# A change to a kernel

A Trainium2 kernel in raw Bass. Each change is traced through the code before it is run; then its result is given, and at the end why.

## The inputs

From the reference program:

~~~python
D_MODEL = 1024
BATCH = 1
SEQ = 256
DEPTH = 2
F32 = jnp.float32
RMS_EPS = 1e-6
NEG = -1e30
N_ATTN_HEADS = 8
ATTN_HEAD_DIM = 64
ATTN_WIDTH = N_ATTN_HEADS * ATTN_HEAD_DIM
REL_BUCKETS = 32
REL_MAX_DIST = 1024
SSD_HEADS = 24
SSD_HEAD_DIM = 64
SSD_INNER = SSD_HEADS * SSD_HEAD_DIM
SSD_GROUPS = 4
SSD_STATE = 128
SSD_CONV = 4
SSD_CHUNK = 128
SSD_XBC = SSD_INNER + 2 * SSD_GROUPS * SSD_STATE
SWA_KV_HEADS = 2
SWA_WINDOW = 128
SWA_BLOCK = 128
GDN_HEADS = 12
GDN_HEAD_DIM = 128
GDN_INNER = GDN_HEADS * GDN_HEAD_DIM
GDN_CONV = 4
GDN_CHUNK = 64
MOBA_BLOCK = 256
MOBA_TOPK = 3
MOBA_QBLOCK = 128
FFN_DIM = 2816
FFN_CONV = 3
MIX_WIDTH = SSD_INNER + ATTN_WIDTH
AB_SIZES = (SSD_INNER, SSD_XBC, SSD_HEADS, ATTN_WIDTH, SWA_KV_HEADS * ATTN_HEAD_DIM, SWA_KV_HEADS * ATTN_HEAD_DIM)
AB_COLS = sum(AB_SIZES)
AB_SPLITS = tuple(int(v) for v in np.cumsum(AB_SIZES)[:-1])
CD_COLS = sum(CD_SIZES)
CD_SPLITS = tuple(int(v) for v in np.cumsum(CD_SIZES)[:-1])
~~~

The reference program's inputs, by name, type and shape:

~~~text
x: float32 [1, 256, 1024]
c: float32 [1, 1024]
rel_bias: float32 [32, 8]
norm_w: float32 [2, 4, 1024]
ada_w: float32 [2, 1024, 6144]
ada_b: float32 [2, 6144]
ab_w_in: float32 [1, 1024, 4888]
ab_w_out: float32 [1, 2048, 1024]
ssd_conv_w: float32 [1, 4, 2560]
ssd_conv_b: float32 [1, 2560]
ssd_dt_bias: float32 [1, 24]
ssd_a_log: float32 [1, 24]
ssd_d: float32 [1, 24]
ssd_norm_w: float32 [1, 1536]
swa_sinks: float32 [1, 8]
cd_w_in: float32 [1, 1024, 7704]
cd_w_out: float32 [1, 2048, 1024]
gdn_conv_w: float32 [1, 4, 4608]
gdn_dt_bias: float32 [1, 12]
gdn_a_log: float32 [1, 12]
gdn_norm_w: float32 [1, 128]
ffn_w_up: float32 [2, 1024, 5632]
ffn_conv_w: float32 [2, 3, 5632]
ffn_conv_b: float32 [2, 5632]
ffn_w_down: float32 [2, 2816, 1024]
~~~

## The kernel

This version passes the check below. Parts that the changes do not touch are left out, as marked.

~~~python
from contextlib import ExitStack
import numpy as np
import concourse.bass as bass
from concourse import mybir
F32 = mybir.dt.float32
F32R = mybir.dt.float32r
ACT = mybir.ActivationFunctionType
ALU = mybir.AluOpType
AX = mybir.AxisListType
ds = bass.ds
P = 128
D_MODEL, SEQ = 1024, 256
# ... lines 13 to 86 left out
def build(nc, w_dram, ada_dram, x_dram, prm_dram, row_dram, cst_dram, bucket_dram, rel_dram, scratch, out_dram):
    with ExitStack() as ctx:
        sem = lambda name: ctx.enter_context(nc.semaphore(name))
# ... lines 90 to 101 left out
        KB = 1024
# ... lines 103 to 161 left out
        lmat = sb("lmat", [P, 2, 4, P], at=arena + 64 * KB)
# ... lines 163 to 171 left out
        k_tok = sb("k_tok", [P, NB, GH, GD], at=arena + 36 * KB)
        attn_t = sb("attn_t", [P, NS, GC], at=arena + 60 * KB)
        state = sb("state", [P, GH, GD], at=arena + 72 * KB)
        dec = sb("dec", [P, NS, GC], at=at_lo + 12 * KB)
        sys_t = sb("sys_t", [P, NS, GC], at=arena + 72 * KB)
        inv = sb("inv", [P, NS, GC], at=at_hi + 12 * KB)
        step_y = sb("step_y", [P, NS, GC], at=at_hi)
        inv_t = sb("inv_t", [P, NS, GC], at=at_lo + 12 * KB)
        off = sb("off", [P, NS, GC], at=arena + 66 * KB)
        egc = sb("egc", [P, NS, P], at=extra)
        q_sq = sb("q_sq", [P, 3, 2, SEQ], at=at_hi + 8 * KB)
        k_junk = sb("k_junk", [P, 4, GD], at=at_hi)
        resid = sb("resid", [P, 2, 2, 4, GD], at=at_hi)
        v_new = sb("v_new", [P, 2, 3, 4, GD], at=at_lo)
        o_tok = sb("o_tok", [P, NB, GH, GD], at=extra)
        o_sq = sb("o_sq", [P, 3, 4, GD], at=at_hi + 8 * KB)
        o_t = sb("o_t", [P, 3, 4, P], at=arena)
        PB = [ctx.enter_context(nc.psum_tensor(f"proj{i}", [P, 512], F32)) for i in range(4)]
        AB = [ctx.enter_context(nc.psum_tensor(f"acc{i}", [P, 512], F32)) for i in range(4)]
        BANKS = PB + AB
        ada_ps = AB[3]
        def C(name, a=0, n=None, p0=0, p1=P):
            n = n or 128
            return cst[p0:p1, CST[name] + a:CST[name] + a + n]
        EPS = cst[:, CST["eps"]:CST["eps"] + 1]
        acc = lambda k: AB[k // 2][:, (k % 2) * SEQ:(k % 2 + 1) * SEQ]
        y_bank = lambda a, b: AB[2 * b + a]
        tile_at = lambda k: 18 + k if k < 4 else k - 4
        in_landed = [sem(f"in_landed{i}") for i in range(5)]
        bias_vec_stored, hankel_landed, out_stored = sem("bias_vec_stored"), sem("hankel_landed"), sem("out_stored")
        w_landed = [sem(f"w_landed{i}") for i in range(4)]
        ada_landed = [sem(f"ada_landed{i}") for i in range(8)]
        w_rounded, w_split, w_used = sem("w_rounded"), sem("w_split"), sem("w_used")
        ada_rows_mm, ada_copied = sem("ada_rows_mm"), sem("ada_copied")
        ada_terms, ada_added, mods_read = sem("ada_terms"), sem("ada_added"), sem("mods_read")
        act_step, dve_step = sem("act_step"), sem("dve_step")
        rel_ones, prm_turned, prm_ready, c_ready = (sem(n) for n in ("rel_ones", "prm_turned", "prm_ready", "c_ready"))
        vec_mm, vec_copied, hankel_mm, bias_ready = (sem(n) for n in ("vec_mm", "vec_copied", "hankel_mm", "bias_ready"))
        gain_made, g_spread, g_copied = (sem(n) for n in ("gain_made", "g_spread", "g_copied"))
        y_first, y_sqd, y_part, y_root, y_scaled, x_ready = (
            sem(n) for n in ("y_first", "y_sqd", "y_part", "y_root", "y_scaled", "x_ready"))
        x_sq, x_part, x_root, x_diag, x_turned, h_plain, h_scaled, h_rounded, h_ready = (
            sem(n) for n in ("x_sq", "x_part", "x_root", "x_diag", "x_turned", "h_plain", "h_scaled", "h_rounded", "h_ready"))
        z_silu = sem("z_silu")
        dt_read, conv_first, conv_taps, conv_done = (sem(n) for n in ("dt_read", "conv_first", "conv_taps", "conv_done"))
        copied = sem("copied")
        dt_copied, dt_turned, v0_copied, v0_turned = (sem(n) for n in ("dt_copied", "dt_turned", "v0_copied", "v0_turned"))
        up_first, up_taps, gelu_done, prod_done, g_rounded, g_ready = (
            sem(n) for n in ("up_first", "up_taps", "gelu_done", "prod_done", "g_rounded", "g_ready"))
        s_scored, s_biased, s_max, s_exp, s_norm = (sem(n) for n in ("s_scored", "s_biased", "s_max", "s_exp", "s_norm"))
        s_turned, s_copied, s_out, s_rounded, s_ready = (
            sem(n) for n in ("s_turned", "s_copied", "s_out", "s_rounded", "s_ready"))
# ... lines 224 to 231 stand in the diff
            sem(n) for n in ("q_sqd", "q_summed", "q_read", "k_sqd", "k_root", "k_scaled"))
        v_turned, v_copied, k_turned, k_copied = (sem(n) for n in ("v_turned", "v_copied", "k_turned", "k_copied"))
        g_cum_mm, g_cum, g_tail, g_tot = (sem(n) for n in ("gdn_cum_mm", "gdn_cum", "gdn_tail", "gdn_total"))
        g_decay_mm, g_diff, g_decay, g_gram_mm, g_gram = (
            sem(n) for n in ("gdn_decay_mm", "gdn_diff", "gdn_decay", "gdn_gram_mm", "gdn_gram"))
        i_off, i_y_mm, i_y, i_z_mm, i_zt_mm, i_inv = (
            sem(n) for n in ("inv_off", "inv_y_mm", "inv_y", "inv_z_mm", "inv_zt_mm", "inv_done"))
        g_scaled = sem("gdn_scaled")
        c_ks_mm, c_resid, c_tr_mm, c_vnew, c_o_mm, c_o, c_u_mm, c_state = (
            sem(n) for n in ("scan_ks_mm", "scan_resid", "scan_tr_mm", "scan_vnew", "scan_o_mm", "scan_o", "scan_u_mm", "scan_state"))
        o_ms = sem("o_ms")
        zeroed, resid_zeroed = sem("zeroed"), sem("resid_zeroed")
        o_sqd, o_root, o_scaled, o_turned, o_mixed, o_rounded = (
            sem(n) for n in ("o_sqd", "o_root", "o_scaled", "o_turned", "o_mixed", "o_rounded"))
        o_split = sem("o_split")
        freed = {}
        totals = {}
        for name, (n0, cnt) in PARTS.items():
            key = {"dt": (dt_read, 1), "conv": (conv_taps, 3), "up": (up_taps, 2)}.get(name[:-1], (copied, 1))
            if name[:-1] in ("out", "down"):
                continue
            for n in range(n0, n0 + cnt):
                at = totals.get(name[:-1] if key[1] > 1 else str(key[0]), 0) + key[1]
                totals[name[:-1] if key[1] > 1 else str(key[0])] = at
                freed[n] = (key[0], at, key[1])
        def bank_id(n):
            name = next(q for q, (n0, cnt) in PARTS.items() if n0 <= n < n0 + cnt)
            if name == "z1":
                return 6 if n >= PARTS["z1"][0] + 4 else 1
            return n % 4 if name[:-1] in ("dt", "conv", "up") else n % 2
        banks = {n: BANKS[bank_id(n)] for n in freed}
        before = {n: max((m for m in freed if m < n and bank_id(m) == bank_id(n)), default=None) for n in freed}
        def units(e, name, step):
            cnt = PARTS[name][1]
            for k in range(min(4, cnt)):
                step(k, 0, k)
            span = 8 if name[:-1] == "down" else 4
            groups = 0 if name[:-1] == "out" else 1 if name[:-1] == "down" else max(cnt - 4, 0) // span
            if groups > 0:
                with e.Fori(0, groups) as g:
                    i = g * (span // 4)
                    for j in range(4, 4 + span):
                        step(4 * i + j, i, j)
            for k in range(min(4, cnt) + span * groups, cnt):
                step(k, 0, k)
        def w_half(n, a):
            s = (2 * n + a) % 4
            return w_hi[:, s], w_lo[:, s], raw[:, n % 4, 4 * a:4 * a + 4]
        def ada_slots(m, count=1):
            units_ = next(q for q in ADA_RINGS if m in q)
            size = ADA_RINGS[units_]
            ring = ada_long if size == 8 else ada_out1 if size == 6 else ada_ssd if units_[0] == 36 else ada_mid if m in ADA_MID else ada_first
            return ring[:, m % size:m % size + count], size
        quad_rows = lambda i: (PB[2 - i % 2] if i < 4 else PB[3] if i > 6 else PB[2] if i == 5 else AB[3])[:, P * (i % 2 + 1):P * (i % 2 + 2)]
        ada_buffer = lambda p: (ada_pairs if 72 <= ADA_GROUPS[p][0] < 92 else ada_sum)[:, p % 2]
        ada_group = lambda m: next(p for p, q in enumerate(ADA_GROUPS) if m in q)
        names = {}
        def S(name, a=0, n=48, p0=0, p1=P):
            names.setdefault(name, len(names))
            assert len(names) <= 34
            return small[p0:p1, names[name], a:a + n]
        NORM_AT = {"y_ms": 0, "y_part": 4, "y_rms": 6, "y_inv": 8, "x_ms": 10, "x_rms": 12, "x_inv": 14, "root_table": 16, "x_part": 17}
        M = lambda name, a, n: S("norm", NORM_AT[name] + a, n)
        def bc(ap, *shape):
            return ap.broadcast_to(list(shape))
        def one(ap):
            return ap.rearrange("p (a t) -> p a t", a=1)
        last_copy = {q: freed[PARTS[q][0] + PARTS[q][1] - 1][1] for q in ("k0", "v0", "z0", "k1", "v1", "z1")}
        O_BANK = (AB[3], PB[2])
        Y_BANK = (AB[2], AB[3], PB[2])
        POSTS = ("out0", "down0", "out1", "down1")
        G_BANKS = ((PB[0], PB[1]), (PB[1], PB[3]), (PB[0], PB[3]), (PB[1], PB[3]))
        G_ROWS = (g_low, g_low, g_high, g_low)
        ADA_BANK = {"down0": PB[0], "q1": PB[3], "k1": PB[3],
                    "v1": PB[3], "out1": PB[1], "down1": PB[2]}
        ADA_AFTER = {("down0", 20): 68, ("q1", 3): 72,
                     ("k1", 1): 74, ("k1", 3): 76, ("v1", 1): 78, ("down1", 3): 92, ("down1", 4): 94}
        for k in (5, 7, 9, 11, 13, 14):
            ADA_AFTER["out1", k] = 80 + k // 2 * 2 - 4
        ADA_AFTER["out1", 14] = 90
        for k in range(5, 20, 4):
            ADA_AFTER["down0", k] = 52 + k - 5
        def k_tail(name, k):
            if name == "out1":
                return not 2 <= k < 14
            count = {"down0": 20}.get(name, 4)
            return k >= count if isinstance(k, int) else count <= 4
        V_BANK = (PB[0], PB[1])
        OUT_STEPS = [(g, b) for g in range(GH // 4) for b in range(NB)]
        GRAM_BANK = (AB[0], AB[1], AB[3], PB[3], PB[0], PB[3])
        SCAN_O = (PB[1], AB[0], AB[1])
        row_half = lambda c: slice(c % 2 * GC, c % 2 * GC + GC)
        SCAN = [(c, g) for c in range(SEQ // GC) for g in range(GH // 4)]
        block = ctx.enter_context(nc.Block())
        @block.sync
        def _(sp):
            def load_w(n, i=0):
                if n >= 4:
                    sp.wait_ge(w_split, 8 * i + 2 * n - 6)
                sp.dma_start(raw[:, n % 4].rearrange("p (o a) b -> p o (a b)", o=1),
                             w_dram[:, ds(4 * i + n, 1), :]).then_inc(w_landed[n % 4], 16)
            def load_ada(m):
                slot, size = ada_slots(m)
                if 24 <= m < 36:
                    sp.wait_ge(ada_rows_mm, m // 4 - 1)
                elif any(m in q and m - size in q for q in ADA_RINGS) and not 16 <= m < 24:
                    if m - size in ADA_SUMMED:
                        sp.wait_ge(ada_terms, 8 * ada_group(m - size) + 8)
                    else:
                        sp.wait_ge(ada_rows_mm, (m - size) // 4 + 1)
                sp.dma_start(slot.rearrange("p o a b -> p o (a b)"), ada_dram[:, m:m + 1, :]).then_inc(ada_landed[m % 8], 16)
            def stream(n0, end):
                if end - n0 >= 4:
                    with sp.Fori(0, (end - n0) // 4) as i:
                        for j in range(4):
                            load_w(n0 + j, i)
                for n in range(n0 + (end - n0) // 4 * 4, end):
                    load_w(n)
            def hankel_load(v):
                src = bass.AP(tensor=scratch.tensor, offset=v * 384, ap=[[1, P], [768, AH], [1, SEQ]])
                sp.dma_start(hankels[v][:, :, :], src).then_inc(hankel_landed, 16)
            sp.dma_start(prm_rows[:, :, :], prm_dram).then_inc(in_landed[0], 16)
            sp.dma_start(cst[:, :], cst_dram).then_inc(in_landed[1], 16)
            for m in range(4):
                load_ada(m)
            sp.dma_start(x[:, :, :], x_dram).then_inc(in_landed[2], 16)
            for m in range(4, 8):
                load_ada(m)
            sp.dma_start(rows[:, :], row_dram.broadcast_to([P, ROW_COLS])).then_inc(in_landed[3], 16)
            sp.dma_start(bucket[0:33, :, :], bucket_dram).then_inc(in_landed[4], 16)
            sp.dma_start(rel[0:32, :], rel_dram).then_inc(in_landed[4], 16)
            for m in range(8, 16):
                load_ada(m)
            for n in range(4):
                load_w(n)
            sp.wait_ge(vec_copied, 1)
            sp.dma_start(scratch, bias_vec[0:AH, :, :]).then_inc(bias_vec_stored, 16)
            sp.wait_ge(bias_vec_stored, 16)
            hankel_load(0)
            n_q0, n_z0, n_out0, n_up0, n_down0, n_q1, n_out1, n_up1 = (
                PARTS[q][0] for q in ("q0", "z0", "out0", "up0", "down0", "q1", "out1", "up1"))
            stream(4, n_q0 + 2)
            for k in range(4):
                load_w(n_q0 + 2 + k)
                load_ada(16 + k)
            load_w(n_z0)
            load_w(n_z0 + 1)
            sp.wait_ge(hankel_mm, 1)
# ... lines 380 to 434 left out
        def _(pe):
# ... lines 436 to 577 left out
            def bias_tiles(layer):
                pe.wait_ge(hankel_landed, 16 * (layer + 1))
                for q in range(4):
                    last = mm(AB[q][:, :], C("reverse"), hankels[layer][:, 2 * q:2 * q + 2, :])
                last.then_inc(hankel_mm, 1)
            def attention(layer):
# ... lines 584 to 589 left out
                for h in range(AH):
# ... lines 591 to 594 left out
                    mm(AB[h % 3][:, 0:SEQ], q_[:, P:2 * P], k_[:, 0:SEQ])
                    mm(AB[h % 3][:, SEQ:SEQ + P], q_[:, 0:P], k_[:, 0:P]).then_inc(s_scored, 1)
# ... lines 597 to 628 left out
                for h in range(AH):
# ... lines 630 to 632 left out
                    for b in range(3):
                        last = pe.transpose(AB[h % 3][:, b * P:b * P + P], scores[:, h, b * P:b * P + P], C("ident"))
# ... lines 635 to 651 left out
            def ssd_outputs(n):
                b, h0 = n // 6, 4 * (n % 6)
                pe.wait_ge(d_mmat, n + 1)
                if n >= 3:
                    pe.wait_ge(d_y, n - 2)
                for q in range(4):
                    h = h0 + q
# ... lines 659 to 663 left out
                last.then_inc(d_y_mm, 1)
            def ssd():
                pe.wait_ge(conv_done, XBC_T)
                def item(m):
                    if m >= 4:
                        pe.wait_ge(d_item, m - 3)
                    return AB[m % 4]
# ... lines 671 to 695 left out
                def decay_rows(n):
                    b, h0 = n // 6, 4 * (n % 6)
                    if n >= 2:
                        pe.wait_ge(d_decay, n - 1)
                    for q in range(4):
                        col = S("da", 24 * b + h0 + q, 1)
                        last = mm(AB[n % 2][:, q * P:q * P + P], bc(col, P, P), C("triu"))
                    last.then_inc(d_decay_mm, 1)
# ... lines 704 to 716 left out
                pe.wait_ge(d_y, 12)
# ... lines 718 to 752 left out
            def turn_keys(n):
# ... lines 754 to 758 left out
                for q in range(4):
                    b, h = (4 * n + q) // GH, (4 * n + q) % GH
                    last = pe.transpose(AB[n % 4][:, q * P:q * P + P], conv1[:, 12 + h, b * P:b * P + P], C("ident"))
                last.then_inc(k_turned, 1)
            def turn_values(n):
# ... lines 764 to 768 left out
                for q in range(4):
                    b, h = (4 * n + q) // GH, (4 * n + q) % GH
                    last = pe.transpose(AB[(n + 2) % 4][:, q * P:q * P + P], conv1[:, 24 + h, b * P:b * P + P], C("ident"))
# ... lines 772 to 778 left out
            def decays(n):
# ... lines 780 to 783 left out
                for q in range(4):
                    last = mm(AB[n % 4][:, q * P:q * P + P], bc(S("da", 4 * n + q, 1), P, P), C("triu_chunk"))
# ... lines 786 to 962 left out
        def _(act):
# ... lines 964 to 982 left out
            def stream(name, before=None, after=None, some=None):
                n0, cnt = PARTS[name]
                def step(k, i, j):
                    n = n0 + j
                    if name in POSTS:
# ... lines 988 to 991 left out
                        if isinstance(k, int) and k == (11 if cnt == MIX_T else 17):
                            gain_rows(POSTS.index(name))
# ... lines 994 to 1009 left out
            def conv(layer):
                dst, base = convs[layer], layer * XBC_T
                cnt = (XBC_T, GQ_T)[layer]
                def first(k, i, j, ps):
                    w = prm[:, ds(PRM[f"conv{layer}_w"] + 3 * cnt + k, 1)]
                    b = prm[:, ds(PRM["conv0_b"] + k, 1)] if layer == 0 else 0.0
                    act.activation(dst[:, ds(k, 1), :], one(ps), ACT.Identity, bias=b, scale=w).then_inc(conv_first, 1)
# ... lines 1017 to 1021 left out
            def up(layer):
                base = 2 * FT * layer
                def first(k, i, j, ps):
# ... lines 1025 to 1028 left out
                    act.activation((yv if half else yg)[:, s], ps, ACT.Identity, bias=b, scale=w).then_inc(up_first, 1)
# ... lines 1030 to 1047 left out
            def post_norm(post):
                end = 2 * sum(PARTS[POSTS[post]])
                def square(a, b):
                    act.activation(y_junk[:, b, a], y_bank(a, b)[:, :], ACT.Square, scale=D_MODEL ** -0.5,
                                   accum_out=M("y_ms", 2 * a + b, 1)).then_inc(y_sqd, 1)
                def root(b):
                    act.wait_ge(y_sqd, 4 * post + 3 + b)
                    act.wait_ge(y_part, post + 1)
                    act.activation(M("y_rms", b, 1), M("y_ms", 2 + b, 1), ACT.Sqrt, bias=M("y_part", b, 1)).then_inc(y_root, 1)
# ... lines 1057 to 1066 left out
            def mean_squares(norm):
                for b in range(NB):
# ... lines 1069 to 1073 left out
                    act.activation(x_junk[:, b, 0:w], x[:, b, 0:w], ACT.Square, scale=D_MODEL ** -0.5, accum_out=M("x_ms", b, 1)).then_inc(x_sq, 1)
# ... lines 1075 to 1077 left out
                    act.activation(M("x_rms", b, 1), M("x_ms", b, 1), ACT.Sqrt, bias=M("x_part", 0, 1) if w == 512 else EPS).then_inc(x_root, 1)
            def pre_norm(norm, first_unit):
# ... lines 1080 to 1088 left out
                for k in range(DT):
# ... lines 1090 to 1092 left out
                    if m % 2 == 0:
                        act.activation(h_hi[:, k], acc(k), ACT.Identity, bias=shift, scale=g).then_inc(h_rounded, 1)
                        act.activation(yr[:, k], acc(k), ACT.Identity, bias=shift, scale=g).then_inc(h_plain, 1)
# ... lines 1096 to 1101 left out
            def attention(layer):
                n8 = AH * layer
                act.wait_ge(s_max, layer + 1)
                for h in range(AH):
# ... lines 1106 to 1111 left out
                    act.activation(scores[:, h, 0:SEQ], scores[:, h, 0:SEQ], ACT.Exp, bias=S("neg_max", h, 1),
                                   accum_out=S("prob_sum", h, 1)).then_inc(s_exp, 1)
                    act.activation(scores[:, h, SEQ:384], scores[:, h, SEQ:384], ACT.Exp, bias=S("neg_max", 8 + h, 1),
# ... lines 1115 to 1119 left out
                if layer == 0:
                    act.activation(S("sink_exp", 0, 16), S("sink_exp", 0, 16), ACT.Exp).then_inc(s_exp, 1)
                if layer == 0:
                    for i in (1, 2):
                        ada_copy(4 + i)
                        stream("z0", copy_z, some=(i,))
                else:
                    stream("z1", z_to_silu, some=(0,))
                for h in range(AH):
                    act.wait_ge(s_turned, n8 + h + 1)
                    if h >= 4:
                        act.wait_ge(s_out, n8 + h - 3)
                    act.activation(probs_t[:, h % 4], AB[h % 3][:, 0:384], ACT.Copy).then_inc(s_copied, 1)
                    if h % 2 == 1 and h >= 3:
                        attention_out(layer, h // 2 - 1)
                    if layer == 0 and h == 4:
                        ada_copy(7)
                    if layer == 0 and h == 5:
                        stream("z0", copy_z, some=(3,))
                    if layer and h in (3, 5, 7):
                        stream("z1", z_to_silu, some=(h // 2,))
                attention_out(layer, 3)
            def attention_out(layer, t):
                act.wait_ge(s_out, AH * layer + 2 * t + 2)
                act.activation(a_hi[:, 18 + t], O_BANK[t % 2][:, 0:SEQ], ACT.Copy).then_inc(s_rounded, 1)
            def gates(layer):
                n = 48 if layer == 0 else 24
                heads = (SSD_H, GH)[layer]
                act.wait_ge(gate_abs, layer + 1)
                act.activation(S("e", 0, n), S("abs", 0, n), ACT.Exp, scale=-1.0).then_inc(gate_exp, 1)
                act.activation(S("a", 0, heads), rows[:, ROW[f"a_log{layer}"]:ROW[f"a_log{layer}"] + heads], ACT.Exp).then_inc(gate_exp, 1)
                act.activation(S("be", 0, 24), S("bx", 0, 24), ACT.Exp, scale=-1.0).then_inc(gate_exp, 1)
                act.wait_ge(gate_ln, layer + 1)
                act.activation(S("ln", 0, n), S("u", 0, n), ACT.Ln).then_inc(gate_exp, 1)
            def copy_z(k, i, j, ps):
                act.activation(zs[:, k], ps, ACT.Copy).then_inc(copied, 1)
            def z_to_silu(k, i, j, ps):
                act.activation(zs1[:, k], ps, ACT.Silu).then_inc(copied, 1)
            def silu_z():
                act.wait_ge(copied, last_copy["z0"])
                for g in range(4):
                    act.activation(zs[:, 3 * g:3 * g + 3], zs[:, 3 * g:3 * g + 3], ACT.Silu).then_inc(z_silu, 1)
            def ssd():
                flat = lambda ap: ap.rearrange("p a b -> p (a b)")
                def item(m, dst, width=512):
                    act.wait_ge(d_item_mm, m + 1)
                    act.activation(dst, AB[m % 4][:, 0:width], ACT.Copy).then_inc(d_item, 1)
                gates(0)
                for m in range(6):
                    item(m, xs_tok[:, m // 3, 512 * (m % 3):512 * (m % 3) + 512])
                item(6, flat(b_tok[:, :, :]))
                ada_copy(8)
                for b in range(NB):
                    item(7 + b, flat(cb[:, b]))
                act.wait_ge(d_cum, 1)
                act.activation(S("tail", 0, 24), S("tail", 0, 24), ACT.Exp).then_inc(d_tail, 1)
                stream("z0", copy_z, some=(4,))
                for g in range(SSD_G):
# ... lines 1178 to 1194 stand in the diff
                        ada_copy(9 + n // 2)
                silu_z()
                for g in range(SSD_G):
                    act.wait_ge(d_gated, g + 1)
                    act.activation(y_sq[:, g], y_ssd[:, 3 * g:3 * g + 3], ACT.Square).then_inc(d_sq, 1)
                    if g == 1:
                        stream("out0", some=(0,))
                stream("out0", some=(1,))
                act.wait_ge(d_sum, SSD_G)
                act.activation(group_rms[:, :], PB[2][:, 0:256], ACT.Sqrt, bias=EPS, scale=1.0 / 384).then_inc(d_root, 1)
                for g in range(SSD_G):
                    stream("out0", some=(2 + g,))
                    act.wait_ge(d_mix, g + 1)
                    act.activation(a_hi[:, 3 * g:3 * g + 3], y_mix[:, 3 * g:3 * g + 3], ACT.Copy).then_inc(d_rounded, 1)
            def square(n):
                if n >= 3:
                    act.wait_ge(q_summed, n - 2)
                act.activation(q_sq[:, n % 3], conv1[:, 2 * n:2 * n + 2], ACT.Square).then_inc(q_sqd, 1)
            def key_squares(n):
                act.wait_ge(k_turned, n + 1)
                if n:
                    act.wait_ge(k_sqd, 4 * n)
                for q in range(4):
                    act.activation(k_junk[:, q], AB[n % 4][:, q * P:q * P + P], ACT.Square,
                                   accum_out=S("k_sum", 4 * n + q, 1)).then_inc(k_sqd, 1)
            def key_root():
                act.wait_ge(k_sqd, 24)
                act.activation(S("k_len", 0, 24), S("k_sum", 0, 24), ACT.Sqrt, bias=EPS).then_inc(k_root, 1)
            def tails():
                act.wait_ge(g_cum, 1)
                act.activation(S("tail", 0, 24), S("tail", 0, 24), ACT.Exp).then_inc(g_tail, 1)
                for j in range(2):
                    act.activation(S(f"tot{j}", 0, 24), S(f"tot{j}", 0, 24), ACT.Exp).then_inc(g_tot, 1)
            def decays(n):
                flat = lambda ap: ap.rearrange("p a b -> p (a b)")
                act.wait_ge(g_diff, n + 1)
                act.activation(flat(egc[:, 4 * n:4 * n + 4]), AB[n % 4][:, :], ACT.Exp)
                d_ = flat(dec[:, 4 * n:4 * n + 4])
                act.activation(d_, d_, ACT.Exp).then_inc(g_decay, 1)
            def gdn():
                flat = lambda ap: ap.rearrange("p a b -> p (a b)")
                for lv in range(1, LEVELS):
                    for m in range(3):
                        s8 = slice(8 * m, 8 * m + 8)
                        act.wait_ge(i_y_mm, 3 * lv + m + 1)
                        act.activation(flat(step_y[:, s8]), BANKS[m][:, :], ACT.Copy).then_inc(i_y, 1)
                        if 3 * (lv - 1) + m + 4 < ZT:
                            stream("z1", z_to_silu, some=(3 * (lv - 1) + m + 4,))
                for n, (c, g) in enumerate(SCAN):
                    b, r, bank = c // 2, row_half(c + 1), SCAN_O[n % 3]
                    act.wait_ge(c_o_mm, n + 1)
                    if n >= 6:
# ... lines 1247 to 1271 left out
            def mixer(layer):
                stream(f"dt{layer}", lambda k, i, j, ps: act.activation(dt_rows[:, :], ps, ACT.Copy).then_inc(dt_copied, 1))
                conv(layer)
                for q in range(4):
# ... lines 1276 to 1279 left out
                    last = act.activation(biases[layer][:, 2 * q:2 * q + 2].rearrange("p a b -> p (a b)"), AB[q][:, :], ACT.Copy)
                last.then_inc(bias_ready, 1)
                query = lambda k, i, j, ps: act.activation(att_q[:, j], ps, ACT.Copy, scale=AD ** -0.5).then_inc(copied, 1)
# ... lines 1283 to 1342 left out
        def _(dve):
# ... lines 1344 to 1350 left out
            def split_half(n, a, i=0):
# ... lines 1352 to 1355 left out
                dve.tensor_tensor(lo, src, hi.bitcast(F32), ALU.subtract).then_inc(w_split, 1)
# ... lines 1357 to 1436 left out
            def up(layer):
# ... lines 1438 to 1450 left out
                def after(k, i, j):
                    if j % 2:
                        pair = 2 * i + j // 2
                        dve.wait_ge(g_rounded, FT * layer + pair + 1)
                        dve.tensor_tensor(a_lo[:, ds(pair, 1), :], prod[:, j // 2 % 2:j // 2 % 2 + 1],
                                          a_hi[:, ds(pair, 1), :].bitcast(F32), ALU.subtract).then_inc(g_ready, 1)
# ... lines 1457 to 1513 left out
            def pre_norm(norm, first_unit):
# ... lines 1515 to 1523 left out
                def rest(k):
# ... lines 1525 to 1529 left out
                    dve.tensor_tensor(h_lo[:, k], yr[:, k], h_hi[:, k].bitcast(F32), ALU.subtract).then_inc(h_ready, 1)
# ... lines 1531 to 1535 left out
            def attention(layer):
# ... lines 1537 to 1539 left out
                for h in range(AH):
                    dve.wait_ge(s_scored, n8 + h + 1)
                    dve.tensor_tensor_reduce(scores[:, h, 0:SEQ], AB[h % 3][:, 0:SEQ], biases[layer][:, h], 1.0, -3e38, ALU.add, ALU.max,
                                             S("max", h, 1)).then_inc(s_biased, 1)
                    dve.tensor_tensor_reduce(scores[:, h, SEQ:384], AB[h % 3][:, SEQ:384], biases[layer][:, h, P:SEQ], 1.0, -3e38, ALU.add, ALU.max,
# ... lines 1545 to 1551 left out
                if layer == 0:
                    link(dve.tensor_tensor(two("max"), two("max"), sink, ALU.max))
                    dve.tensor_tensor(two("sink_exp"), sink, two("max"), ALU.subtract)
# ... lines 1555 to 1570 left out
                        link(dve.reciprocal(heads(S("inv_sum", 0, 16), h // 4), heads(S("prob_sum", 0, 16), h // 4)))
                    dve.tensor_scalar(scores[:, h, 0:SEQ], scores[:, h, 0:SEQ], S("inv_sum", h, 1), None, ALU.mult)
                    dve.tensor_scalar(scores[:, h, SEQ:384], scores[:, h, SEQ:384], S("inv_sum", 8 + h, 1), None, ALU.mult).then_inc(s_norm, 1)
                    if layer == 0 and h in (3, 7):
                        stream("z0", some=(1 + h // 4,))
                if layer:
                    systems(2)
                for t in range(4):
                    if layer:
                        stream("z1", some=(t,))
                    dve.wait_ge(s_rounded, 4 * layer + t + 1)
                    dve.tensor_tensor(a_lo[:, 18 + t], O_BANK[t % 2][:, 0:SEQ], a_hi[:, 18 + t].bitcast(F32), ALU.subtract).then_inc(s_ready, 1)
                    if layer == 0 and t == 1:
                        stream("z0", some=(3,))
            def gates(layer):
                n, heads = (48, SSD_H) if layer == 0 else (24, GH)
                link(dve.scalar_tensor_tensor(S("abs", 0, n), S("dtx", 0, n), -1.0, S("dtx", 0, n), ALU.mult, ALU.max))
                if layer == 0:
                    link(dve.memset(S("bx", 0, 24), 0.0))
                dve.tensor_scalar(S("relu", 0, n), S("dtx", 0, n), 0.0, None, ALU.max).then_inc(gate_abs, 1)
                dve.wait_ge(gate_exp, 4 * layer + 3)
                link(dve.tensor_scalar(S("u", 0, n), S("e", 0, n), 1.0, None, ALU.add))
                link(dve.tensor_scalar(S("um", 0, n), S("u", 0, n), -1.0, None, ALU.add))
                dve.tensor_scalar(S("be1", 0, 24), S("be", 0, 24), 1.0, None, ALU.add).then_inc(gate_ln, 1)
                link(dve.tensor_tensor(S("um", 0, n), S("e", 0, n), S("um", 0, n), ALU.subtract))
                link(dve.reciprocal(S("ur", 0, n), S("u", 0, n)))
                dve.wait_ge(gate_ln, layer + 1)
                link(dve.reciprocal(S("beta", 0, 24), S("be1", 0, 24)))
                link(dve.tensor_tensor(S("um", 0, n), S("um", 0, n), S("ur", 0, n), ALU.mult))
                link(dve.tensor_tensor(S("um", 0, n), S("um", 0, n), S("relu", 0, n), ALU.add))
                dve.wait_ge(gate_exp, 4 * layer + 4)
                link(dve.tensor_tensor(S("dt", 0, n), S("um", 0, n), S("ln", 0, n), ALU.add))
                two = lambda t: S(t, 0, n).rearrange("p (a b) -> p a b", a=2)
                a_ = bc(S("a", 0, heads).rearrange("p (a b) -> p a b", a=1), P, 2, heads)
                dve.scalar_tensor_tensor(two("da"), two("dt"), -1.0, a_, ALU.mult, ALU.mult).then_inc(gate_ready, 1)
            def ssd():
                gates(0)
                dve.wait_ge(in_landed[3], 16)
                for half in range(2):
                    r = slice(half * 64, half * 64 + 64)
                    link(dve.tensor_copy(S("d", 0, 12, half * 64, half * 64 + 64), rows[r, ROW["d"] + half:ROW["d"] + 24:2]))
                for b in range(NB):
                    heads = xs_tok[:, b].rearrange("p (h d) -> p h d", h=24)
                    dve.wait_ge(d_item, 3 * b + 3)
                    dve.tensor_tensor(heads, heads, bc(S("dt", 24 * b, 24).rearrange("p (h d) -> p h d", d=1), P, 24, 64),
                                      ALU.mult).then_inc(d_stepped, 1)
                dve.wait_ge(d_cum_mm, 1)
                link(dve.tensor_copy(S("cum", 0, 48), PB[2][:, 0:48]))
                dve.tensor_tensor(S("tail", 0, 24), PB[2][:, 48:72], S("cum", 0, 24), ALU.subtract).then_inc(d_cum, 1)
                dve.wait_ge(d_tail, 1)
                dve.wait_ge(d_stepped, 1)
                dve.tensor_tensor(xd[:, :].rearrange("p (h d) -> p h d", h=24), xs_tok[:, 0].rearrange("p (h d) -> p h d", h=24),
# ... lines 1623 to 1628 stand in the diff
                    if n >= 2:
                        dve.wait_ge(d_y_mm, n - 1)
                    for g in range(h0 // HPG, (h0 + 3) // HPG + 1):
                        q = slice(max(HPG * g - h0, 0), min(HPG * g + HPG - h0, 4))
                        one = (P, q.stop - q.start, P)
                        if b:
                            dve.tensor_tensor(cexp[:, n % 2, q], cexp[:, n % 2, q], bc(conv0[:, 16 + g:17 + g, P:2 * P], *one), ALU.mult)
                        last = dve.tensor_tensor(mmat[:, n % 2, q], lmat[:, n % 2, q], bc(cb[:, b, g:g + 1], *one), ALU.mult)
                    last.then_inc(d_mmat, 1)
                def outputs(n):
                    b, t0 = n // 6, 2 * (n % 6)
                    dve.wait_ge(d_y_mm, n + 1)
                    for q in range(2):
                        c = slice(b * P, b * P + P)
                        last = dve.scalar_tensor_tensor(y_ssd[:, t0 + q, c], conv0[:, t0 + q, c], S("d", t0 + q, 1),
                                                        Y_BANK[n % 3][:, q * P:q * P + P], ALU.mult, ALU.add)
                    last.then_inc(d_y, 1)
# ... lines 1646 to 1667 stand in the diff
                dve.reciprocal(group_inv[:, :], group_rms[:, :]).then_inc(d_inv, 1)
                stream("out0", some=(1,))
                for g in range(SSD_G):
                    dve.wait_ge(d_spread, g // 2 + 1)
                    for k in range(3 * g, 3 * g + 3):
                        last = dve.scalar_tensor_tensor(y_mix[:, k], y_ssd[:, k], prm[:, PRM["ssd_norm"] + k:PRM["ssd_norm"] + k + 1],
                                                        PB[g // 2][:, (g % 2) * SEQ:(g % 2 + 1) * SEQ], ALU.mult, ALU.mult)
                    last.then_inc(d_mix, 1)
                    stream("out0", some=(2 + g,))
                    mix_rest(g)
            def mix_rest(g):
                dve.wait_ge(d_rounded, g + 1)
                for k in range(3 * g, 3 * g + 3):
                    dve.tensor_tensor(a_lo[:, k], y_mix[:, k], a_hi[:, k].bitcast(F32), ALU.subtract).then_inc(mix_ready, 1)
            stack = lambda ap, n: bc(ap.rearrange("p (s d) -> p s d", d=1), ap.shape[0], ap.shape[1], n)
            three = lambda bank: bank[:, :].rearrange("p (a d) -> p a d", a=8)
            def decay_sums():
                dve.wait_ge(g_cum_mm, 1)
                link(dve.tensor_copy(S("cum", 0, 24), PB[2][:, 0:24]))
                for j in range(2):
                    dve.tensor_copy(S(f"tot{j}", 0, 24), PB[2][:, 48 + 24 * j:72 + 24 * j])
                dve.tensor_tensor(S("tail", 0, 24), PB[2][:, 24:48], S("cum", 0, 24), ALU.subtract).then_inc(g_cum, 1)
            def keys(n):
                dve.wait_ge(g_tail, 1)
                dve.wait_ge(k_sqd, 4 * n + 4)
                b, h = 4 * n // GH, 4 * n % GH
                dve.tensor_tensor(k_tok[:, b, h:h + 4], AB[n % 4][:, :].rearrange("p (a d) -> p a d", a=4),
                                  stack(S("tail", 4 * n, 4), GD), ALU.mult).then_inc(k_copied, 1)
            def scaled_beta():
                dve.wait_ge(k_sqd, 24)
                link(dve.tensor_scalar(S("k_inv", 0, 24), S("k_sum", 0, 24), EPS_COL, None, ALU.add))
                link(dve.reciprocal(S("k_inv", 0, 24), S("k_inv", 0, 24)))
                link(dve.tensor_tensor(S("beta", 0, 24), S("beta", 0, 24), S("k_inv", 0, 24), ALU.mult))
            def value_tiles(n):
                dve.wait_ge(k_root, 1)
                dve.wait_ge(v_turned, n + 1)
                b, h = 4 * n // GH, 4 * n % GH
                dve.tensor_tensor(v_tok[:, b, h:h + 4], AB[(n + 2) % 4][:, :].rearrange("p (a d) -> p a d", a=4),
                                  stack(S("k_len", 4 * n, 4), GD), ALU.mult).then_inc(v_copied, 1)
            def decays(n):
                keep = bc(C("keep_chunk", 0, GC).rearrange("p (a d) -> p a d", a=1), P, 4, GC)
                dve.wait_ge(g_decay_mm, n + 1)
                ps = AB[n % 4][:, :].rearrange("p (a d) -> p a d", a=4)
                for j in range(2):
                    r = slice(j * GC, j * GC + GC)
                    last = dve.tensor_tensor(dec[r, 4 * n:4 * n + 4], ps[r, :, r], stack(S("cum", 4 * n, 4, r.start, r.stop), GC), ALU.subtract)
                link(last)
                dve.tensor_tensor(dec[:, 4 * n:4 * n + 4], dec[:, 4 * n:4 * n + 4], keep, ALU.min).then_inc(g_diff, 1)
            def query_lengths():
                dve.wait_ge(q_summed, 6)
                dve.tensor_scalar(S("o_eps", 0, 24), PB[3][:, 96:120], EPS_COL, EPS_COL * GD, ALU.add, ALU.mult).then_inc(q_read, 1)
            def off_blocks(lv, m):
# ... lines 1720 to 1722 left out
            def systems(m):
# ... lines 1724 to 1734 left out
                dve.tensor_tensor(inv_t[:, s8], ident, off[:, s8], ALU.subtract)
            def gdn():
# ... lines 1737 to 1740 left out
                for lv in range(LEVELS):
                    if lv == 0:
                        for m in range(3):
                            s8 = slice(8 * m, 8 * m + 8)
                            dve.wait_ge(i_y_mm, m + 1)
                            dve.tensor_tensor(inv[:, s8], ident, three(BANKS[m]), ALU.subtract).then_inc(i_inv, 1)
# ... lines 1747 to 1750 left out
                    if lv:
                        for m in range(3):
                            s8 = slice(8 * m, 8 * m + 8)
                            dve.wait_ge(i_inv, 3 * (lv - 1) + m + 1)
                            if lv < LEVELS - 1:
                                dve.wait_ge(i_z_mm, 3 * (lv - 1) + m + 1)
                                dve.tensor_tensor(inv[:, s8], inv[:, s8], three(BANKS[3 + m]), ALU.subtract)
                            dve.wait_ge(i_zt_mm, 3 * (lv - 1) + m + 1)
                            dve.tensor_tensor(inv_t[:, s8], inv_t[:, s8], three(BANKS[m]), ALU.subtract).then_inc(i_inv, 1)
# ... lines 1760 to 1763 left out
                def residual(n):
# ... lines 1765 to 1770 left out
                    else:
                        dve.wait_ge(c_ks_mm, n - 2)
                        dve.tensor_tensor(resid[r, c % 2, n % 2], v_tok[r, b, 4 * g:4 * g + 4],
                                          BANKS[0][r, :].rearrange("p (a d) -> p a d", a=4), ALU.subtract).then_inc(c_resid, 1)
# ... lines 1775 to 1803 left out
                def o_rest(n):
# ... lines 1805 to 1807 left out
                    dve.tensor_tensor(a_lo[:, 4 * g:4 * g + 4, t], o_t[:, n % 3], a_hi[:, 4 * g:4 * g + 4, t].bitcast(F32),
                                      ALU.subtract).then_inc(o_split, 1)
# ... lines 1810 to 1812 left out
                def scale(n):
# ... lines 1814 to 1822 left out
                scale(0)
                scale(1)
                stream("out1", some=(0,))
                for n, (g, b) in enumerate(OUT_STEPS):
                    if n + 2 < len(OUT_STEPS):
                        scale(n + 2)
# ... lines 1829 to 1945 left out
        both = np.stack([unit_columns(w, 0, FT), unit_columns(w, FT * P, FT)], axis=2)
# ... lines 1947 to 1971 left out
~~~

## The check

Each version is built for the chip and then run in the instruction-level simulator with its race detector on. The run must end, and the outputs must be finite and agree with the reference within bounds. A version can fail by a data race, a semaphore race, a deadlock, NaN or inf, wrong values, a read of memory that it has not written, or a refusal by the build. The simulator fills memory that was never written with NaN and refuses most reads of bytes that still belong to an earlier tile.

## Change 1, to the kernel above

~~~diff
--- before.py
+++ after.py
@@ -224,8 +224,8 @@
         gate_abs, gate_exp, gate_ln, gate_ready = (sem(n) for n in ("gate_abs", "gate_exp", "gate_ln", "gate_ready"))
         d_item_mm, d_item, d_cum_mm, d_cum, d_tail, d_xd = (sem(n) for n in ("ssd_item_mm", "ssd_item", "ssd_cum_mm", "ssd_cum", "ssd_tail", "ssd_xd"))
         d_stepped = sem("ssd_stepped")
-        d_decay_mm, d_masked, d_shifted, d_decay, d_mmat, d_y_mm, d_y = (
-            sem(n) for n in ("ssd_decay_mm", "ssd_masked", "ssd_shifted", "ssd_decay", "ssd_mmat", "ssd_y_mm", "ssd_y"))
+        d_decay_mm, d_masked, d_diff, d_shifted, d_decay, d_mmat, d_y_mm, d_y = (
+            sem(n) for n in ("ssd_decay_mm", "ssd_masked", "ssd_diff", "ssd_shifted", "ssd_decay", "ssd_mmat", "ssd_y_mm", "ssd_y"))
         d_gated, d_sq, d_sum, d_root, d_inv, d_spread, d_mix, d_rounded, mix_ready = (
             sem(n) for n in ("ssd_gated", "ssd_sq", "ssd_sum", "ssd_root", "ssd_inv", "ssd_spread", "ssd_mix", "ssd_rounded", "mix_ready"))
         q_sqd, q_summed, q_read, k_sqd, k_root, k_scaled = (
@@ -1178,17 +1178,19 @@
                     item(9 + g, h_in[:, 384 * g:384 * g + 384], 384)
                 for n in range(12):
                     act.wait_ge(d_decay_mm, n + 1)
+                    if n >= 2:
+                        act.wait_ge(d_mmat, n - 1)
+                    for q in (2, 3):
+                        last = act.activation(lmat[:, n % 2, q], AB[n % 2][:, q * P:q * P + P], ACT.Relu, scale=-1.0,
+                                              bias=S("cum", 24 * (n // 6) + 4 * (n % 6) + q, 1))
+                    last.then_inc(d_shifted, 1)
                     if n >= 6:
                         act.wait_ge(d_y_mm, n - 1)
                         act.activation(flat(cexp[:, n % 2]), AB[n % 2][:, :], ACT.Exp)
-                    if n >= 2:
-                        act.wait_ge(d_mmat, n - 1)
-                    for q in range(4):
-                        last = act.activation(lmat[:, n % 2, q], AB[n % 2][:, q * P:q * P + P], ACT.Relu, scale=-1.0,
-                                              bias=S("cum", 24 * (n // 6) + 4 * (n % 6) + q, 1))
-                    last.then_inc(d_shifted, 1)
+                    act.wait_ge(d_diff, n + 1)
+                    act.activation(flat(lmat[:, n % 2, 0:2]), flat(lmat[:, n % 2, 0:2]), ACT.Exp)
                     act.wait_ge(d_shifted, n + 1)
-                    act.activation(flat(lmat[:, n % 2]), flat(lmat[:, n % 2]), ACT.Exp, scale=-1.0).then_inc(d_decay, 1)
+                    act.activation(flat(lmat[:, n % 2, 2:4]), flat(lmat[:, n % 2, 2:4]), ACT.Exp, scale=-1.0).then_inc(d_decay, 1)
                     if n < 7:
                         stream("z0", copy_z, some=(5 + n,))
                     if n % 2 and n < 8:
@@ -1623,6 +1625,15 @@
                                   bc(S("tail", 0, 24).rearrange("p (h d) -> p h d", d=1), P, 24, 64), ALU.mult).then_inc(d_xd, 1)
                 dve.wait_ge(d_item, 9)
                 stream("z0", some=(4,))
+                def diff(n):
+                    b, h0 = n // 6, 4 * (n % 6)
+                    dve.wait_ge(d_decay_mm, n + 1)
+                    if n >= 2:
+                        dve.wait_ge(d_mmat, n - 1)
+                    for q in range(2):
+                        last = dve.tensor_scalar(lmat[:, n % 2, q], AB[n % 2][:, q * P:q * P + P], S("cum", 24 * b + h0 + q, 1), 0.0,
+                                                 ALU.subtract, ALU.min)
+                    last.then_inc(d_diff, 1)
                 def weights(n):
                     b, h0 = n // 6, 4 * (n % 6)
                     dve.wait_ge(d_decay, n + 1)
@@ -1646,22 +1657,25 @@
                 def gate(g):
                     t = slice(3 * g, 3 * g + 3)
                     dve.wait_ge(z_silu, g + 1)
-                    dve.wait_ge(d_y, (8, 9, 11, 12)[g])
+                    dve.wait_ge(d_y, (8, 12, 12, 12)[g])
                     dve.tensor_tensor(y_ssd[:, t], y_ssd[:, t], zs[:, t], ALU.mult).then_inc(d_gated, 1)
                 for b in range(NB):
                     dve.tensor_tensor(cb[:, b], cb[:, b], bc(one(C("triu")), P, SSD_G, P), ALU.mult).then_inc(d_masked, 1)
+                diff(0)
                 for n in range(12):
+                    if n in (0, 6):
+                        dve.wait_ge(d_masked, n // 6 + 1)
                     if n < 7:
                         stream("z0", some=(5 + n,))
-                    if n in (0, 6):
-                        dve.wait_ge(d_masked, n // 6 + 1)
+                    if n < 11:
+                        diff(n + 1)
                     weights(n)
                     if n:
                         outputs(n - 1)
                 gate(0)
+                outputs(11)
                 gate(1)
                 gate(2)
-                outputs(11)
                 gate(3)
                 stream("out0", some=(0,))
                 dve.wait_ge(d_root, 1)
~~~

### Trace

1. Hunks in order.
   - Hunk 1 adds semaphore `d_diff` (`ssd_diff`).
   - Hunk 2 (ACT) moves Relu ahead of the cexp Exp and limits it to q = 2, 3. The Exp over `lmat` splits into 0:2 (scale 1, after `d_diff`) and 2:4 (scale -1, after `d_shifted`). It touches `lmat`, `cexp`, AB[0] and AB[1].
   - Hunk 3 (DVE) adds `diff(n)`. It reads AB[n % 2], columns 0:256, and `S("cum")`, writes `lmat[:, n % 2, 0:2]`, and increments `d_diff`.
   - Hunk 4 changes the `gate` thresholds to (8, 12, 12, 12), moves the `d_masked` wait above the z0 stream, puts `diff(0)` before the loop and `diff(n + 1)` before `weights(n)`, and puts `outputs(11)` before `gate(1)`.

2. Is the arithmetic the same? The old value was exp(-relu(cum - row)). The new q = 0, 1 value is min(row - cum, 0) followed by Exp with scale 1. Since -relu(a) = min(-a, 0), the two are equal. The cum index `24 * b + h0 + q` equals ACT's `24 * (n // 6) + 4 * (n % 6) + q`; at n = 7, q = 1 both give 29. The mask in `cb` is unchanged. Values agree up to rounding.

3. Are the new operands legal? `tensor_scalar` has one PSUM tensor input, a [P, 1] fp32 pointer scalar in SBUF, an immediate 0.0, and an SBUF output. The Trainium skill's PSUM page allows VectorE one PSUM tensor input and does not count pointer scalars. `flat(lmat[:, n % 2, 0:2])` merges two adjacent 128-column rows, so the rearrange is contiguous. `S("cum", ...)` is an existing name, so the 34-name assertion is not touched. One semaphore is added.

4. Who writes each input before its first read? `S("cum", 0, 48)` is written by DVE from PB[2] under `link`, and `d_cum` is incremented after it, ahead of `diff(0)` on the same queue. `lmat` 0:2 is written by `diff(n)`, and ACT exponentiates it after `act.wait_ge(d_diff, n + 1)`. At n = 0 that needs 1, and `diff(0)` supplies it. `lmat` 2:4 is written by Relu, then read after `d_shifted` reaches n + 1. `weights(n)` waits for `d_decay` n + 1, which sits on the last Exp. The 0:2 Exp has no increment but precedes that one on ACT's FIFO, just as the cexp Exp does.

5. Is slot reuse of `lmat` safe? `diff(2)` overwrites slot 0 after `d_mmat` >= 1, which means `weights(0)` has read it and, through `d_decay` 1, ACT has exponentiated it. Middle trip: `diff(7)` waits for 6, and `weights(5)` was the last reader of slot 1. Last trip: `diff(11)` waits for 10, and `weights(9)` was the last reader. ACT's Relu waits for the same values. The first write at arena + 64 KB is now also made by DVE; the earlier tenants of those bytes are in lines left out, so that point stays open. The path to it runs through `d_item` 9 and `d_decay_mm` 1.

6. Is bank reuse by PE safe? `decay_rows(n)` waits for `d_decay` >= n - 1 for n >= 2. `decay_rows(2)` overwrites AB[0] after `d_decay` 1. That increment follows ACT's own reads and its wait on `d_diff` 1, so `diff(0)` has finished reading. At n = 11, `d_decay` 10 covers `diff(9)` in the same way. No read-after-overwrite appears.

7. Can the lookahead deadlock? DVE at trip n needs `d_decay_mm` n + 2 before `weights(n)`. PE's `decay_rows(n + 1)` needs `d_decay` n, which is ACT item n - 1. That needs `diff(n - 1)`, issued two trips earlier. For n = 5: `diff(6)` needs `d_decay_mm` 7, hence `d_decay` 5 (item 4), hence `diff(4)`, issued in trip 3. The chain closes unless PE issues `ssd_outputs(n)` before `decay_rows(n + 1)`. That order is in lines 704 to 716, left out. The two-bank pattern is compatible with PE running ahead but does not prove it. ACT's `d_y_mm` n - 1 at n = 6 needs output group 4, which needs `weights(4)`. DVE reaches that without ACT item 6.

8. Does the z0 stream interlock? At trip n DVE streams z0 part 5 + n before `diff(n + 1)`; ACT streams the same part after item n. Item n needs `diff(n)`, issued in trip n - 1, or before the loop for n = 0. So DVE waiting on ACT's rounding for part 5 + n does not stop ACT from reaching it. Moving the `d_masked` wait earlier costs nothing, because DVE's own earlier multiplies raise it.

9. Are the gates right? Second-half outputs write tiles 2 * (n % 6) and the next one. `gate(0)` covers tiles 0 to 2, done by outputs 6 and 7, so `d_y` 8. `gate(1)` to `gate(3)` wait for 12, and `outputs(11)` now runs before `gate(1)`. It waits for `d_y_mm` 12, fed after `weights(11)`. `gate(0)` waits for `z_silu` 1, after ACT's loop, which needs only `diff(11)`. No wait is stranded.

10. What orders the two engines' reads of one PSUM bank? ACT: `act.wait_ge(d_decay_mm, n + 1)`, then Relu on AB[n % 2] columns 256:512, and for n >= 6 an Exp over all 512 columns. DVE: `dve.wait_ge(d_decay_mm, n + 1)`, then two `tensor_scalar` reads of AB[n % 2] columns 0:256. Both cover all 128 partitions. ACT's only wait on DVE's new instructions, `d_diff`, stands after these bank reads. DVE has no wait on `d_shifted` before `diff`.
    - n = 0: both are released by `d_decay_mm` = 1 on AB[0].
    - n = 1: both need 2 on AB[1]. DVE does not wait for ACT item 0 there, since `weights(0)` follows `diff(1)`. DVE may be in its reads when ACT arrives.
    - n = 6: `diff(6)` against ACT's Relu and whole-bank Exp on AB[0], both released by 7.
    - n = 11: the same on AB[1], released by 12.

11. Do disjoint columns or read-only access excuse it? The Trainium skill's PSUM page says ScalarE and VectorE on the same bank and quadrant at once raise `PSUM_COLLISION`, reads against reads included, even at disjoint columns, and that colliding reads mostly return wrong data. Before the change only ACT read these banks in this loop, and PE was held off by `d_decay`. In the printed GDN code, ACT's `decays` reads AB[n % 4] only after `g_diff`, and DVE's `keys` waits for `k_sqd` 4n + 4 before reading the bank that ACT squared. The new block has no such wait.

12. Weighing. Arithmetic, slot reuse, semaphore counts and gates close. PE's issue order and the earlier tenant of `lmat` are unseen. The standing fault is the unordered ACT and DVE access to AB[0] in trip 0, repeated on each later trip. It is a missing order on every schedule, although actual overlap depends on timing. The remaining doubt is whether the race detector counts a bank conflict between two readers. The forecast is a PSUM bank conflict, reported first at AB[0].

Verdict before the run: it fails with a data race (chance of passing: 27 in 100).

### Result

The version failed with a data race.

~~~text
PsumBankConflict: PSUM bank conflict (core 0): Activation READ(acc0) and the earlier DVE READ(acc0) both use PSUM bank 4, partitions 0-31, and nothing orders them: the earlier instruction is DVE instruction #233 and engine Activation is only synchronized with DVE instructions through #227.
Prior Instruction I-9554 : DVE TensorScalarPtr out=[dt.float32@lmat_106_set+128:[[1024, 128], [1, 128]]] in=[dt.float32@acc0_set+128:[[512, 128], [1, 128]], dt.float32@small_61_set+625:[[1632, 128], [1, 1]], 0] op0=AluOpType.subtract reverse0=False op1=AluOpType.min reverse1=False apply_transpose=False is_tensor_scalar_addr=False is_scalar_tensor_tensor=False is_tensor_tensor_scan=False negate_second_output=False  update:S[ssd_diff]++1
Current Instruction I-7245 : ACT Activation wait:S[ssd_decay_mm]>=1 out=[dt.float32@lmat_106_set+256:[[1024, 128], [1, 128]]] in=[dt.float32@acc0_set+256:[[512, 128], [1, 128]], dt.float32@small_61_set+626:[[1632, 128], [1, 1]], -1, 0] func=ActivationFunctionType.Relu 
~~~

## Trying a fix

Step 10 found this: acc0 is AB[0]; I-9554 is the q = 0 read in `diff(0)`, I-7245 the Relu at q = 2, waiting only for `ssd_decay_mm` 1. Moving `act.wait_ge(d_diff, n + 1)` ahead of every ACT bank read orders Relu and cexp Exp on all trips.

~~~diff
--- before.py
+++ after.py
@@ -1179,4 +1179,5 @@
                 for n in range(12):
                     act.wait_ge(d_decay_mm, n + 1)
+                    act.wait_ge(d_diff, n + 1)
                     if n >= 2:
                         act.wait_ge(d_mmat, n - 1)
@@ -1188,5 +1189,4 @@
                         act.wait_ge(d_y_mm, n - 1)
                         act.activation(flat(cexp[:, n % 2]), AB[n % 2][:, :], ACT.Exp)
-                    act.wait_ge(d_diff, n + 1)
                     act.activation(flat(lmat[:, n % 2, 0:2]), flat(lmat[:, n % 2, 0:2]), ACT.Exp)
                     act.wait_ge(d_shifted, n + 1)
~~~

ACT now reads a bank only after `diff(n)` has finished there. The reverse order holds too: `diff(n + 2)` follows `decay_rows(n + 2)`, which waits for `d_decay` n + 1. No count changes, and `diff(n)` needs nothing from ACT item n, so the moved wait should close no cycle. PE's left-out issue order in lines 704 to 716 could still deadlock with the lookahead, and later faults may have been hidden. A pass is likely. Chance of passing: 83 in 100.

The patched version passed the check.

The run confirms that the wait before the Relu orders both engines' reads in the simulator (not run on a chip). The try says "I-9554 is the q = 0 read"; `acc0` +128 makes it q = 1. The patch cures the fault: it gives up the overlap of `diff(n)` with ACT's reads of the same bank, and the moved wait does not order `diff(n + 1)` after item n. For n = 0 to 6, `stream("z0", some=(5 + n,))` stands before `diff(n + 1)` on DVE and may hold it until after item n; the lines that would show this are left out.

## Why change 1 failed

The deciding rule, given by the Trainium skill's PSUM page, is one engine per bank and quadrant at a time, reads and disjoint columns included. Before the change these reads were safe because ACT alone read the banks in this loop, with PE held off by `d_decay`. By that page an overlap on a chip raises `PSUM_COLLISION` and mostly returns wrong data; not run on one.

The trace in hindsight. The forecast was right, for the right cause. Step 10 decided it, and step 11 supplied the rule.

One clause of step 9 is too narrow: ACT's loop does not need "only `diff(11)`". At n = 11 it also waits for `d_mmat` 10 and `d_y_mm` 10. DVE has run `weights(9)` and `outputs(9)` before `gate(0)`, so neither wait depends on a later DVE instruction, and the step's conclusion stands. One clause of step 10, "DVE does not wait for ACT item 0 there", is unsupported: `stream("z0", some=(5,))` precedes `diff(1)`, step 8 allowed that DVE's stream may wait on ACT's rounding, and those lines are left out. The fault in trip 0 does not rest on it.

The failing run settles step 12's doubt: two readers count as a conflict. The patched version keeps the lookahead and DVE's first write to `lmat`, and it passed. So PE's issue order (step 7) brought no deadlock in the check, and the earlier tenant of `lmat` (step 5) brought no reported race; the left-out lines themselves remain unseen.

To carry over. When two of TensorE, ScalarE and VectorE come to access one PSUM bank and quadrant, as when part of an evacuation moves from ScalarE to VectorE, check that a wait, direct or through other engines, orders their accesses, reads against reads included. Different columns, read-only access and a shared producer semaphore do not supply that order.
